# A change to a kernel

A Trainium2 kernel in Tile. Each change is traced through the code before it is run; then its result is given, and at the end why.

## The inputs

From the reference program:

~~~python
D_MODEL = 2048
BATCH = 1
SEQ = 128
DEPTH = 1
DEC_BATCH = 1
DEC_SEQ = 256
PAST_LEN = 128
GRID_W = 64
N_HEADS_A = 16
HEAD_DIM_A = 64
WIDTH_A = N_HEADS_A * HEAD_DIM_A
NA_ROWS = 8
NA_COLS = 16
N_GROUPS_B = 8
GROUP_DIM_B = 128
WIDTH_B = N_GROUPS_B * GROUP_DIM_B
CHUNK = 128
MIX_WIDTH = WIDTH_A + WIDTH_B
IN_WIDTH = 3 * WIDTH_A + 2 * WIDTH_B
D_FF = 5632
N_MOD = 9
EPS = 1e-6
Q_BLOCK = 128
NEG_INF = -1e30
kernel_name = "hybrid_natten_gmlp_macaron_prefix_dit"
_first_inputs = setup_inputs
_narrow_inputs = setup_inputs
~~~

The reference program's inputs, by name, type and shape:

~~~text
x_prompt: float32 [1, 128, 2048]
x_sample: float32 [1, 256, 2048]
cache_k: float32 [1, 1, 128, 16, 64]
cache_v: float32 [1, 1, 128, 16, 64]
c: float32 [1, 2048]
c_ctx: float32 [2048]
w_ada: float32 [1, 2048, 18432]
b_ada: float32 [1, 18432]
ffn1_norm: float32 [1, 2048]
ffn1_w_gate: float32 [1, 2048, 5632]
ffn1_w_up: float32 [1, 2048, 5632]
ffn1_w_down: float32 [1, 5632, 2048]
mix_norm: float32 [1, 2048]
w_in: float32 [1, 2048, 5120]
rpb: float32 [1, 16, 15, 31]
gmlp_norm: float32 [1, 1024]
w_s: float32 [1, 8, 128, 128]
b_s: float32 [1, 8, 128]
out_norm_a: float32 [1, 1024]
out_norm_b: float32 [1, 1024]
w_out: float32 [1, 2048, 2048]
ffn2_norm: float32 [1, 2048]
ffn2_w_gate: float32 [1, 2048, 5632]
ffn2_w_up: float32 [1, 2048, 5632]
ffn2_w_down: float32 [1, 5632, 2048]
final_norm: float32 [2048]
~~~

## The kernel

This version passes the check below. Parts that the changes do not touch are left out, as marked.

~~~python
from collections import deque
from contextlib import ExitStack
import concourse.bass as bass
import concourse.tile as tile
from concourse import mybir
from concourse.masks import make_identity
F32 = mybir.dt.float32
F32R = mybir.dt.float32r
BF16 = mybir.dt.bfloat16
AF = mybir.ActivationFunctionType
ALU = mybir.AluOpType
AX = mybir.AxisListType
P = 128
D = 2048
KT = D // P
T = 384
TC = 128
FF = 5632
NFF = FF // P
NMOD = 9
HD = 64
CW = 512
CK = 4
NRAW = 4
NADA = 2
EPS = 1e-6
GRID_W = 64
WIN = 16
NEG = -1e30
QUARTERS = (6, 6, 6, 4)
G0 = QUARTERS[0]
SEGS = ((0, TC), (TC, T))
TS = T + 2
BLOCKS = ((0, 2), (2, 4), (4, 6), (6, 8), (8, 12), (12, 16))
ADA_UNITS = tuple(((0, k0, k1), (1, k0, k1)) for k0, k1 in BLOCKS) + (tuple((2, k, k + 4) for k in range(0, KT, 4)),)
ADA_AFTER = (1,) * 44
NSEL = 8
C_BADA = 0
C_G1 = C_BADA + NMOD * KT
C_GM = C_G1 + KT
C_G2 = C_GM + KT
C_GF = C_G2 + KT
C_NA = C_GF + KT
C_NB = C_NA + 8
C_NG = C_NB + 8
C_MASK = C_NG + 8
C_SEL = C_MASK + GRID_W
NPAR = C_SEL + NSEL
MIX_ORDER = (("qk", 0), ("v", 0), ("qk", 1), ("v", 1), ("qk", 2), ("qk", 3),
             ("vg", 0), ("u", 0), ("vg", 1), ("u", 1))
def stage_halves(st):
    k0, k1 = BLOCKS[st]
    pairs = [(g, k) for g in range(G0) for k in range(k0, k1)]
    return [pairs[i:i + 2] for i in range(0, len(pairs), 2)]
def plan():
    kinds, pieces = [], []
    wh = 0
    def take_a():
        pieces.append((len(kinds), None))
        kinds.append("A")
    def take_w():
        nonlocal wh
        if wh % 2 == 0:
            kinds.append("W")
            take_w.chunk = len(kinds) - 1
        pieces.append((take_w.chunk, wh % 2))
        wh += 1
    for _ in range(2 * BLOCKS[0][1]):
        take_a()
    for n in ADA_AFTER:
        take_w()
        for _ in range(n):
            take_a()
    for _ in range(sum(len(stage_halves(st)) for st in range(len(BLOCKS))) - len(ADA_AFTER)):
        take_w()
    rest = 4 * (QUARTERS[0] // 2)
    for n in QUARTERS[1:]:
        rest += 4 * n + 4 * (n // 2)
    rest += 4 * len(MIX_ORDER) + 16
    for n in QUARTERS:
        rest += 4 * n + 4 * (n // 2)
    for _ in range(2 * rest):
        take_w()
    return kinds, pieces
class Kernel:
    def __init__(self, ctx, tc, a):
        self.ctx, self.tc, self.nc, self.a = ctx, tc, tc.nc, a
    def setup(self):
        tc, nc, ctx, a = self.tc, self.nc, self.ctx, self.a
        self.main = ctx.enter_context(tc.tile_pool(name="main", bufs=1))
        self.rot = ctx.enter_context(tc.tile_pool(name="rot", bufs=2))
        self.wp = ctx.enter_context(tc.tile_pool(name="wp", bufs=3))
        self.acc = ctx.enter_context(tc.tile_pool(name="acc", bufs=5, space=bass.MemoryType.PSUM))
        self.mp = ctx.enter_context(tc.tile_pool(name="mp", bufs=3, space=bass.MemoryType.PSUM))
        self.dram = ctx.enter_context(tc.tile_pool(name="spill", bufs=1, space=bass.MemoryType.DRAM))
        self.par = self.tile1([P, NPAR], "par")
        nc.sync.dma_start(out=self.par, in_=a["par"])
        self.ones = self.tile1([P, P], "ones")
        nc.vector.memset(self.ones, 1.0 / 1024.0)
# ... lines 100 to 102 left out
        nc.vector.memset(self.eps, EPS)
        xall = self.tile1([P, KT, T], "x")
        self.xall = xall
        self.x = [xall[:, k, :] for k in range(KT)]
        self.hh = self.tile1([P, KT, TS], "hh", F32R)
        self.hl = self.tile1([P, KT, TS], "hl", F32R)
        self.m = [self.tile1([P, KT, 2], f"m{j}") for j in range(NMOD)]
        self.s = self.tile1([P, KT, 2], "s")
        self.kinds, self.pieces = plan()
        self.order = {k: [i for i, x in enumerate(self.kinds) if x == k] for k in "WA"}
        self.issued = {"W": 0, "A": 0}
        self.freed = {"W": 0, "A": 0}
        self.next_split = 0
        self.pos = 0
        self.slot = 0
        self.at = {}
        self.late = True
        self.wide = False
        self.defer = deque()
        self.room = 0
        self.limit = {"W": len(self.kinds), "A": 2 * BLOCKS[0][1]}
        self.raw = {}
        self.split = {}
        self.bg = deque()
    def later(self, slot, fn):
        self.at.setdefault(max(slot, self.slot), []).append(fn)
    def tile1(self, shape, name, dt=F32):
        return self.main.tile(shape, dt, tag=name, name=name)
    def tmp(self, tag, shape=(P, T), pool=None, bufs=None):
        pool = pool or self.rot
        return pool.tile(list(shape), F32, tag=tag, name=tag, bufs=bufs)
    def bank(self, u=0):
        if u == 3 and self.wide:
            return self.misc()
        return self.acc.tile([P, CW], F32, tag="acc", name="acc")
    def misc(self):
        return self.mp.tile([P, CW], F32, tag="mp", name="mp")
    def pump(self):
        nc = self.nc
        room = {"W": self.room, "A": NADA}
        while True:
            can = [self.order[k][n] for k, n in self.issued.items()
                   if n < min(len(self.order[k]), self.freed[k] + room[k], self.limit[k])]
            if not can:
                return
            c = min(can)
            k = self.kinds[c]
            if k == "A":
                raw = self.start.tile([P, CK * CW], F32, tag="rawa", name="rawa", bufs=NADA)
                src = self.a["wada_s"][self.issued[k]]
            else:
                raw = self.wp.tile([P, CK * CW], F32, tag="raw", name="raw", bufs=NRAW)
                src = self.a["ws"][self.issued[k]]
            (nc.gpsimd if k == "A" and self.issued[k] >= 6 else nc.sync).dma_start(out=raw, in_=src)
            self.raw[c] = raw
            self.issued[k] += 1
    def ahead(self):
        nc = self.nc
        while len(self.split) < 3 and self.next_split < len(self.pieces):
            c, half = self.pieces[self.next_split]
            if half is not None:
                if c not in self.raw:
                    break
                src = self.raw[c][:, half * 1024:(half + 1) * 1024]
                hi = self.wp.tile([P, 1024], F32R, tag="whi", name="whi")
                lo = self.wp.tile([P, 1024], F32R, tag="wlo", name="wlo")
                nc.scalar.copy(hi, src)
                nc.vector.tensor_sub(lo, src, hi.bitcast(F32))
                self.split[self.next_split] = (hi, lo)
                if half == 1:
                    self.done(c)
            self.next_split += 1
    def done(self, c):
        del self.raw[c]
        self.freed[self.kinds[c]] += 1
        self.pump()
    def half(self):
        if not self.late or self.pos not in self.split:
            self.ahead()
        c, half = self.pieces[self.pos]
        assert half is not None
        parts = self.split.pop(self.pos)
        self.pos += 1
        for fn in self.at.pop(self.slot, ()):
            fn()
        self.slot += 1
        if self.bg:
            self.bg.popleft()()
        return parts
    def three(self, bank, wh, wl, xh, xl, first, last, n):
        nc = self.nc
        o, xh, xl = bank[:, :n], xh[:, :n], xl[:, :n]
        nc.tensor.matmul(o, lhsT=wl, rhs=xh, start=first, stop=False)
        nc.tensor.matmul(o, lhsT=wh, rhs=xl, start=False, stop=False)
        nc.tensor.matmul(o, lhsT=wh, rhs=xh, start=False, stop=last)
    def prod_w(self, banks, xs, kts, first, last, after=None, n=T):
        hi, lo = self.half()
        for u in range(4):
            for kk, kt in enumerate(kts):
                w0 = kk * CW + u * P
                self.three(banks[u], hi[:, w0:w0 + P], lo[:, w0:w0 + P], *xs(kt),
                           first and kk == 0, last and kk == 1, n)
            if last and after is not None:
                after(u)
    def prod_x(self, banks, xs, kts, first, last, after=None):
        nc = self.nc
        hi, lo = self.half()
# ... lines 210 to 220 left out
    def h_of(self, kt):
        return self.hh[:, kt, :], self.hl[:, kt, :]
    def ada_rows(self):
        nc = self.nc
        ct = self.tmp("ct", (P, KT, 2), bufs=1)
        nc.sync.dma_start(out=ct, in_=self.a["cT"])
        self.csil = self.start.tile([P, KT, 30 + NSEL], F32, tag="csil", name="csil", bufs=1)
        nc.vector.memset(self.csil, 0.0)
        nc.scalar.activation(self.csil[:, :, NSEL - 2:NSEL], ct, AF.Silu)
    def ada_chunk(self):
        nc = self.nc
        c, half = self.pieces[self.pos]
        assert half is None
        self.pos += 1
        unit = self.units[0]
        n = self.ada_n
        self.ada_n += 1
        nk = unit[0][2] - unit[0][1]
        cols = nk * P
        part, kc = n // nk, n % nk
        if n == 0:
            self.ada_bank = self.misc()
        raw = self.raw[c]
        nsub = CK * CW // cols
        w0 = NSEL - 2 - 2 * part
        done = n == nk * len(unit) - 1
        for q in range(nsub):
            r = 32 * (q % 4)
            nc.tensor.matmul(self.ada_bank[r:r + 32, :cols], lhsT=self.csil[:, nsub * kc + q, w0:w0 + 32],
                             rhs=raw[:, q * cols:(q + 1) * cols], start=n == 0 and q < 4,
                             stop=done and q >= nsub - 4, tile_position=(0, r))
        self.done(c)
        if not done:
            return
        sb = self.start.tile([P, CW], F32, tag="adasb", name="adasb", bufs=1)
        nc.vector.tensor_copy(sb[:, :cols], self.ada_bank[:, :cols])
        self.units.popleft()
        self.ada_n = 0
        self.defer.append(lambda: self.ada_unit(sb, unit, nk))
    def ada_unit(self, sb, unit, nk):
        nc = self.nc
        o = self.misc()
        w = 2 * len(unit)
        sel = self.par[:, C_SEL:C_SEL + w]
        for i in range(nk):
            nc.tensor.matmul(o[:, w * i:w * (i + 1)], lhsT=sb[:, i * P:(i + 1) * P], rhs=sel,
                             start=True, stop=True)
        ov = o[:, 0:w * nk].rearrange("p (a b) -> p a b", b=w)
        for part, (j, k0, k1) in enumerate(unit):
            b = self.par[:, C_BADA + j * KT + k0:C_BADA + j * KT + k1]
            nc.vector.tensor_tensor(out=self.m[j][:, k0:k1, :], in0=ov[:, :, 2 * part:2 * part + 2],
                                    in1=b.rearrange("p (a b) -> p a b", b=1).to_broadcast([P, nk, 2]), op=ALU.add)
        if j == 1:
            self.scales(0, C_G1, k0, k1)
            if k1 == KT:
                self.make_h(self.rs, *range(k0, k1))
            else:
                self.shift_cols(k0, k1)
                self.make_raw(*range(k0, k1))
    def settle(self):
        while self.defer:
            self.defer.popleft()()
    def scales(self, j, cg, k0=0, k1=KT):
        nc = self.nc
        g = self.par[:, cg + k0:cg + k1]
        nc.vector.scalar_tensor_tensor(
            out=self.s[:, k0:k1, :], in0=self.m[j + 1][:, k0:k1, :], scalar=1.0,
            in1=g.rearrange("p (a b) -> p a b", b=1).to_broadcast([P, k1 - k0, 2]),
            op0=ALU.add, op1=ALU.mult)
        self.shift = self.m[j]
    def csb_load(self, kh, slot):
        nc = self.nc
        def load():
            self.csb = self.ada.tile([P, 2, 1024], F32, tag="csb", name="csb", bufs=1)
            src = self.a["crow"]
            nc.gpsimd.dma_start(out=self.csb, in_=bass.AP(tensor=src.tensor, offset=src.offset + kh * 1024,
                                                        ap=[[0, P], [D, 2], [1, 1024]]))
        def act():
            nc.scalar.activation(self.csb, self.csb, AF.Silu)
        self.later(slot, load)
        self.later(slot + 2, act)
    def ada_queue(self, seq):
        self.aq = list(seq)
        self.aq_dma = self.aq_done = 0
        self.aw = {}
        self.seen = {}
    def ada_pump(self):
        while self.aq_dma < min(self.aq_done + 3, len(self.aq)):
            j, kt, kh = self.aq[self.aq_dma]
            t = self.ada.tile([P, 1024], F32, tag="adaw", name="adaw", bufs=3)
            self.nc.gpsimd.dma_start(out=t, in_=self.a["wada_t"][j - 2, kt, kh])
            self.aw[self.aq_dma] = t
            self.aq_dma += 1
    def ada_tile(self):
        nc = self.nc
        if self.aq_done >= len(self.aq):
            return
        self.ada_pump()
        j, kt, kh = self.aq[self.aq_done]
        t = self.aw.pop(self.aq_done)
        for v in range(2):
            acc = self.m[j][:, kt, v:v + 1]
            init = acc if (j, kt) in self.seen else self.par[:, C_BADA + j * KT + kt:C_BADA + j * KT + kt + 1]
            scr = self.ada.tile([P, 1024], BF16, tag="scr", name="scr", bufs=1)
            nc.vector.tensor_tensor_reduce(out=scr, in0=t, in1=self.csb[:, v, :], scale=1.0, scalar=init,
                                           op0=ALU.mult, op1=ALU.add, accum_out=acc)
        self.seen[(j, kt)] = True
        self.aq_done += 1
    def half_gate(self, j):
        self.nc.vector.tensor_scalar_mul(self.m[j], self.m[j], 0.5)
    def square(self, src):
        sq = self.tmp("sq", (P, TS))[:, :T]
        self.nc.scalar.square(sq, src)
        return sq
    def square_in(self, ssq, src, first):
        if first:
            self.nc.scalar.square(ssq, src)
        else:
            sq = self.square(src)
            self.nc.vector.tensor_add(ssq, ssq, sq)
    def grown(self, kt, ssq, raw):
        if raw:
            self.raw_hi(kt)
        sq = ssq if kt == 0 else self.square(self.x[kt])
        if kt == 0:
            self.nc.scalar.square(ssq, self.x[kt])
        def rest():
            if raw:
                self.raw_lo(kt)
            if kt:
                self.nc.vector.tensor_add(ssq, ssq, sq)
        self.settle()
        self.defer.append(rest)
    def rstd(self, ssq, width):
        nc = self.nc
        b = self.misc()
        nc.tensor.matmul(b[:, :T], lhsT=self.ones, rhs=ssq, start=True, stop=True)
        f = 1024.0 / width
        y, t, rs = self.tmp("sq", (P, TS))[:, :T], self.tmp("t"), self.tmp("rs")
        nc.scalar.activation(y, b[:, :T], AF.Abs_reciprocal_sqrt, bias=self.eps, scale=f)
        nc.vector.tensor_mul(t, y, y)
        nc.vector.scalar_tensor_tensor(out=t, in0=b[:, :T], scalar=EPS / f, in1=t, op0=ALU.add, op1=ALU.mult)
        nc.vector.tensor_scalar(out=t, in0=t, scalar1=-0.5 * f, scalar2=1.5, op0=ALU.mult, op1=ALU.add)
        nc.vector.tensor_mul(rs, t, y)
        return rs
    def shift_cols(self, k0=0, k1=KT):
        nc = self.nc
        nc.scalar.copy(self.hh[:, k0:k1, T:TS], self.shift[:, k0:k1, :])
        nc.vector.tensor_sub(self.hl[:, k0:k1, T:TS], self.shift[:, k0:k1, :],
                             self.hh.bitcast(F32)[:, k0:k1, T:TS])
    def raw_hi(self, kt):
        nc = self.nc
        for v, (a, b) in enumerate(SEGS):
            nc.scalar.activation(self.hh[:, kt, a:b], self.x[kt][:, a:b], AF.Copy, scale=self.s[:, kt, v:v + 1])
    def raw_lo(self, kt):
        nc = self.nc
        for v, (a, b) in enumerate(SEGS):
            nc.vector.scalar_tensor_tensor(out=self.hl[:, kt, a:b], in0=self.x[kt][:, a:b],
                                           scalar=self.s[:, kt, v:v + 1], in1=self.hh.bitcast(F32)[:, kt, a:b],
                                           op0=ALU.mult, op1=ALU.subtract)
    def make_raw(self, *kts):
        for kt in kts:
            self.raw_hi(kt)
        for kt in kts:
            self.raw_lo(kt)
    def make_h(self, rs, *kts):
        nc = self.nc
        hf = self.hh.bitcast(F32)
        for k in range(0, len(kts), 2):
            pair = [(kt, self.tmp("t")) for kt in kts[k:k + 2]]
            for kt, t in pair:
                for v, (a, b) in enumerate(SEGS):
                    nc.vector.scalar_tensor_tensor(out=t[:, a:b], in0=self.x[kt][:, a:b],
                                                   scalar=self.s[:, kt, v:v + 1], in1=rs[:, a:b],
                                                   op0=ALU.mult, op1=ALU.mult)
            for kt, t in pair:
                for v, (a, b) in enumerate(SEGS):
                    nc.scalar.activation(self.hh[:, kt, a:b], t[:, a:b], AF.Identity,
                                         bias=self.shift[:, kt, v:v + 1])
            for kt, t in pair:
                for v, (a, b) in enumerate(SEGS):
                    nc.vector.scalar_tensor_tensor(out=self.hl[:, kt, a:b], in0=t[:, a:b],
                                                   scalar=self.shift[:, kt, v:v + 1], in1=hf[:, kt, a:b],
                                                   op0=ALU.add, op1=ALU.subtract)
    def raw_out(self, src, rs):
        nc = self.nc
        t = self.tmp("t")
        nc.vector.tensor_mul(t, src[:, :T], rs)
        c = self.tmp("c", (P, 2))
        nc.vector.tensor_copy(c, src[:, T:TS])
        return t, c
    def glu(self, gi, u, src, rs=None, c=None):
        nc = self.nc
        f = 2 * gi + u // 2
        t = src
        if rs is not None:
            t, c = self.raw_out(src, rs)
        if u % 2 == 0:
            self.sil = self.ffn.tile([P, T], F32, tag="sil", name="sil", bufs=2)
            if c is None:
                nc.scalar.activation(self.sil, t, AF.Silu)
                return
            for v, (a, b) in enumerate(SEGS):
                nc.scalar.activation(self.sil[:, a:b], t[:, a:b], AF.Silu, bias=c[:, v:v + 1])
            return
        g = self.tmp("t")
        if c is None:
            nc.vector.tensor_mul(g, self.sil, t)
        else:
            for v, (a, b) in enumerate(SEGS):
                nc.vector.scalar_tensor_tensor(out=g[:, a:b], in0=t[:, a:b], scalar=c[:, v:v + 1],
                                               in1=self.sil[:, a:b], op0=ALU.add, op1=ALU.mult)
        gh, gl = self.gh[f][:, :T], self.gl[f][:, :T]
        nc.scalar.copy(gh, g)
        nc.vector.tensor_sub(gl, g, gh.bitcast(F32))
    def first_group(self, ssq, after):
        banks = [self.bank(u) for u in range(4)]
        rs = None
        for hf in range(8):
            self.prod_w(banks, self.h_of, (2 * hf, 2 * hf + 1), hf == 0, hf == 7,
                        lambda u: after(u, banks[u], rs), n=TS)
            if hf == 2:
                rs = self.rstd(ssq, float(D))
            if hf >= 4:
                self.make_h(rs, 2 * hf - 8, 2 * hf - 7)
        for i in range(4):
            self.later(self.slot + i, lambda kt=8 + 2 * i: self.make_h(rs, kt, kt + 1))
    def group_gu(self, gi):
        banks = [self.bank(u) for u in range(4)]
        for hf in range(8):
            self.prod_w(banks, self.h_of, (2 * hf, 2 * hf + 1), hf == 0, hf == 7,
                        lambda u: self.glu(gi, u, banks[u][:, :T]))
    def add_x(self, kt, src, gate):
        nc = self.nc
        for v, (a, b) in enumerate(SEGS):
            nc.vector.scalar_tensor_tensor(out=self.x[kt][:, a:b], in0=src[:, a:b], scalar=gate[:, kt, v:v + 1],
                                           in1=self.x[kt][:, a:b], op0=ALU.mult, op1=ALU.add)
    def down(self, ng, gate, ssq, raw=False):
        nch = ng // 2
        g_of = lambda f: (self.gh[f], self.gl[f])
        if raw:
            self.shift_cols()
        for dg in range(4):
            banks = [self.bank(u) for u in range(4)]
            def after(u):
                kt = 4 * dg + u
                self.add_x(kt, banks[u], gate)
                if ssq is not None:
                    self.grown(kt, ssq, raw)
            for hf in range(2 * nch):
                self.prod_w(banks, g_of, (2 * hf, 2 * hf + 1), hf == 0, hf == 2 * nch - 1, after)
            self.settle()
    def open_ffn(self, st):
        self.ffn = st.enter_context(self.tc.tile_pool(name="ffn", bufs=1))
    def g_tile(self, f):
        self.gh[f] = self.ffn.tile([P, TS], F32R, tag=f"gh{f}", name=f"gh{f}")
        self.gl[f] = self.ffn.tile([P, TS], F32R, tag=f"gl{f}", name=f"gl{f}")
    def g_tiles(self):
        self.gh, self.gl = {}, {}
        for f in range(2 * G0):
            self.g_tile(f)
    def first_quarter_staged(self):
        nc = self.nc
        parts = {}
        last = len(BLOCKS) - 1
        def after(st, g, u, bank):
            f = 2 * g + u // 2
            src = bank[:, :TS]
            if st == 0:
                tag = ("gh", "gl")[u % 2] + str(f)
                parts[f, u % 2] = self.ffn.tile([P, TS], F32, tag=tag, name="part_" + tag)
                if u % 2:
                    nc.vector.tensor_copy(parts[f, u % 2], src)
                else:
                    nc.scalar.copy(parts[f, u % 2], src)
                return
            part = parts[f, u % 2]
            if st < last:
                nc.vector.tensor_add(part, part, src)
                if st == last - 1:
                    nc.vector.tensor_mul(part[:, :T], part[:, :T], self.rs)
                return
            tot = self.tmp("sq", (P, TS))
            nc.vector.tensor_add(tot[:, :T], part[:, :T], src[:, :T])
            c = self.tmp("c", (P, 2))
            nc.vector.tensor_copy(c, part[:, T:TS])
            if u % 2 == 1:
                self.g_tile(f)
            self.glu(g, u, tot[:, :T], c=c)
        slot = 0
        banks = {}
        for st, (k0, k1) in enumerate(BLOCKS):
            for pairs in stage_halves(st):
                hi, lo = self.half()
                order = [(kk, u) for kk in range(2) for u in range(4)]
                if k1 - k0 > 1:
                    order.sort(key=lambda o: o[1])
                for kk, u in order:
                    g, kt = pairs[kk]
                    if kt == k0:
                        banks[g, u] = self.bank(u)
                    w0 = kk * CW + u * P
                    self.three(banks[g, u], hi[:, w0:w0 + P], lo[:, w0:w0 + P], *self.h_of(kt),
                               kt == k0, kt == k1 - 1, TS if st < last else T)
                    if kt == k1 - 1:
                        after(st, g, u, banks.pop((g, u)))
                self.ahead()
                self.settle()
                for _ in range(ADA_AFTER[slot] if slot < len(ADA_AFTER) else 0):
                    self.ada_chunk()
                slot += 1
    def open_mix(self, st):
        self.mix = st.enter_context(self.tc.tile_pool(name="mix", bufs=1))
    def mt(self, tag, shape, bufs=1):
        return self.mix.tile(list(shape), F32, tag=tag, name=tag, bufs=bufs)
    def group_qk(self, i, ssq=None):
        nc = self.nc
        qt = self.mt("qT", (P, 2, T), 2)
        kt_ = self.mt("kT", (P, 2, CW), 2)
        self.qT[i], self.kT[i] = qt, kt_
        nc.sync.dma_start(out=kt_[:, :, T:CW], in_=self.a["ckT"][:, 2 * i:2 * i + 2, :])
        def after(u, bank, rs=None):
            if rs is None:
                if u < 2:
                    nc.scalar.mul(qt[:, u, :], bank[:, :T], HD ** -0.5)
                else:
                    nc.vector.tensor_copy(kt_[:, u - 2, 0:T], bank[:, :T])
                return
            t, c = self.raw_out(bank, rs)
            if u < 2:
                nc.vector.tensor_scalar_mul(c, c, HD ** -0.5)
            for v, (a, b) in enumerate(SEGS):
                nc.scalar.activation(qt[:, u, a:b] if u < 2 else kt_[:, u - 2, a:b], t[:, a:b], AF.Identity,
                                     bias=c[:, v:v + 1], scale=HD ** -0.5 if u < 2 else 1.0)
# ... lines 555 to 569 left out
        banks = [self.bank() for _ in range(3)]
        def after(tt):
            for e in range(2):
                nc.scalar.copy(vs[e][:, tt, :], banks[tt][:, 256 * e:256 * (e + 1)])
# ... lines 574 to 578 left out
    def att_bias(self, pair, e):
        nc = self.nc
        mask = self.par[:, C_MASK:C_MASK + GRID_W].rearrange("p (a b) -> p a b", a=1).to_broadcast([P, 8, GRID_W])
        b = self.mt("bias", (P, 2, 256), 3)
        nc.sync.dma_start(out=b, in_=self.a["bias"][2 * pair + e])
        bv = b.rearrange("p a (r k) -> p (a r) k", k=GRID_W)
        nc.gpsimd.tensor_tensor(out=bv, in0=bv, in1=mask, op=ALU.add)
        self.bias[(pair, e)] = b
# ... lines 587 to 594 left out
        bias = self.bias.pop((pair, e))
# ... lines 596 to 646 left out
    def att_ct(self):
        nc = self.nc
        pt = self.mt("pTc", (P, 2, TC), 2)
        b = self.misc()
        for e in range(2):
            nc.tensor.transpose(b[:, e * TC:(e + 1) * TC], self.SC[:, e, :], self.ident)
        nc.vector.tensor_copy(pt, b[:, 0:2 * TC].rearrange("p (a b) -> p a b", a=2))
        self.PTC = pt
# ... lines 655 to 671 left out
    def queue_att(self, i):
        for pr in range(2):
            self.bg += [lambda pr=pr: self.att_s(i, pr, 0), lambda pr=pr: self.att_s(i, pr, 1),
                        lambda pr=pr: self.att_c(i, pr), lambda: self.att_t(0), lambda: self.att_t(1),
                        self.att_ct, lambda pr=pr: self.att_v(i, pr)]
    def group_vg(self, j):
        nc = self.nc
        vg = self.mt("vg", (P, 3, CW), 1)
        banks = [self.bank() for _ in range(3)]
        st = self.mt("st", (P, 2, 12), 2)
        def after(tt):
            nc.scalar.activation(vg[:, tt, :], banks[tt], AF.Gelu_apprx_tanh)
            for g in range(4):
                sq = self.tmp("sq", (P, TS))
                seg = vg[:, tt, g * P:(g + 1) * P]
                nc.vector.tensor_tensor_reduce(out=sq[:, 0:P], in0=seg, in1=seg, scale=1.0, scalar=0.0,
                                               op0=ALU.mult, op1=ALU.add,
                                               accum_out=st[:, 0, 4 * tt + g:4 * tt + g + 1])
        for hf in range(8):
            self.prod_x(banks, self.h_of, (2 * hf, 2 * hf + 1), hf == 0, hf == 7, after)
        def norm():
            v, y, t = (self.mt(n, (P, 12), 2) for n in ("n0", "n1", "n2"))
            nc.scalar.activation(y, st[:, 0, :], AF.Abs_reciprocal_sqrt, bias=self.eps, scale=1.0 / P)
            nc.vector.tensor_scalar(out=v, in0=st[:, 0, :], scalar1=1.0 / P, scalar2=EPS, op0=ALU.mult, op1=ALU.add)
            nc.vector.tensor_mul(t, y, y)
            nc.vector.scalar_tensor_tensor(out=t, in0=v, scalar=-0.5, in1=t, op0=ALU.mult, op1=ALU.mult)
            nc.vector.scalar_tensor_tensor(out=st[:, 1, :], in0=t, scalar=1.5, in1=y, op0=ALU.add, op1=ALU.mult)
            for tt in range(3):
                for g in range(4):
                    seg = vg[:, tt, g * P:(g + 1) * P]
                    nc.vector.tensor_scalar_mul(seg, seg, st[:, 1, 4 * tt + g:4 * tt + g + 1])
        def gate(g):
            gg = 4 * j + g
            b = self.misc()
# ... lines 706 to 714 left out
        for g in range(4):
            self.later(self.slot + 3 + g, lambda g=g: gate(g))
    def group_u(self, j, late):
        nc = self.nc
        banks = [self.bank(u) for u in range(4)]
        if j == 0:
            self.ssb = self.tmp("ssq")
        def after(u):
            gg = 4 * j + u
            t = self.tmp("t")
            nc.scalar.activation(t, banks[u][:, :T], AF.Gelu_apprx_tanh)
            nc.vector.tensor_mul(self.x[8 + gg], self.x[8 + gg], t)
            self.square_in(self.ssb, self.x[8 + gg], gg == 0)
        for hf in range(8):
            self.prod_w(banks, self.h_of, (2 * hf, 2 * hf + 1), hf == 0, hf == 7, after)
            late(hf)
    def out_h(self, rs, *kts):
        nc = self.nc
        ts = [(kt, self.tmp("t"), self.par[:, C_NA + kt:C_NA + kt + 1]) for kt in kts]
        for kt, t, g in ts:
            nc.vector.tensor_mul(t, self.x[kt], rs)
        for kt, t, g in ts:
            nc.scalar.activation(self.hh[:, kt, :T], t, AF.Copy, scale=g)
        for kt, t, g in ts:
            nc.vector.scalar_tensor_tensor(out=self.hl[:, kt, :T], in0=t, scalar=g,
                                           in1=self.hh.bitcast(F32)[:, kt, :T],
                                           op0=ALU.mult, op1=ALU.subtract)
    def mixer(self, ssq):
        nc, a = self.nc, self.a
        self.qT, self.kT, self.V, self.S, self.PT, self.bias = {}, {}, {}, {}, {}, {}
        self.wsT = self.mt("wsT", (P, 8, P))
        nc.sync.dma_start(out=self.wsT, in_=a["wsT"])
        self.bs = self.mt("bs", (P, 8, P))
        src = a["bs"]
        nc.sync.dma_start(out=self.bs, in_=bass.AP(tensor=src.tensor, offset=src.offset, ap=[[0, P], [P, 8], [1, P]]))
        keep = self.dram.tile([P, KT, T], F32, tag="keep", name="keep")
        self.later(self.slot + 12, lambda: nc.sync.dma_start(out=keep, in_=self.xall))
        self.att_bias(0, 0)
        self.att_bias(0, 1)
        self.ssa = self.tmp("ssq")
        have = set()
        for kind, j in MIX_ORDER:
            if kind == "qk":
                self.group_qk(j, ssq if j == 0 else None)
                have.add(("qk", j))
            elif kind == "v":
                self.group_v(j)
                have |= {("v", 2 * j), ("v", 2 * j + 1)}
            elif kind == "vg":
                self.group_vg(j)
            else:
                def late(hf):
                    if j == 0:
                        return
                    if hf == 2:
                        assert not self.bg
                        self.rsa = self.rstd(self.ssa, 1024.0)
                    if hf in (3, 4, 5, 6):
                        self.out_h(self.rsa, 2 * hf - 6, 2 * hf - 5)
                self.group_u(j, late)
            for i in range(4):
                if ("qk", i) in have and ("v", i) in have and ("att", i) not in have:
                    have.add(("att", i))
                    self.queue_att(i)
        self.keep = keep
    def mixer_tail(self, hf):
        if hf == 0:
            self.rsb = self.rstd(self.ssb, 1024.0)
        elif hf < 3:
            for kt in (4 + 4 * hf, 6 + 4 * hf):
                self.out_h(self.rsb, kt, kt + 1)
            if hf == 2:
                for k in range(0, KT, 4):
                    self.nc.sync.dma_start(out=self.xall[:, k:k + 4, :], in_=self.keep[:, k:k + 4, :])
    def w_out(self, gate, ssq):
        self.shift_cols()
        for dg in range(4):
            banks = [self.bank(u) for u in range(4)]
            def after(u):
                kt = 4 * dg + u
                self.add_x(kt, banks[u], gate)
                self.grown(kt, ssq, False)
            for hf in range(8):
                self.prod_w(banks, self.h_of, (2 * hf, 2 * hf + 1), hf == 0, hf == 7, after)
                if dg == 0:
                    self.mixer_tail(hf)
                if dg == 3 and hf != 6:
                    self.make_raw(*(range(2 * hf, 2 * hf + 2) if hf < 6 else range(12, 16)))
            self.settle()
    def spread(self, runs, first, end):
        gap = 4
        gaps = [0 if kh is None else gap for _, kh in runs]
        slots = [sl for sl in range(first, end) if sl not in self.ends]
        width = (len(slots) - sum(gaps)) / sum(n for n, _ in runs)
        pos = 0.0
        for (n, kh), g in zip(runs, gaps):
            if kh is not None:
                self.csb_load(kh, slots[int(pos) + 1])
            pos += g
            for i in range(n):
                self.later(slots[int(pos + i * width)], self.ada_tile)
            pos += n * width
    def run(self):
        nc, a = self.nc, self.a
        self.setup()
        first = sum(len(stage_halves(st)) for st in range(len(BLOCKS)))
        groups = [QUARTERS[0]] * 4
        for n in QUARTERS[1:]:
            groups += [8] * n + [n] * 4
        groups += [8] * (len(MIX_ORDER) + 4)
        for n in QUARTERS:
            groups += [8] * n + [n] * 4
        self.ends = set()
        for n in groups:
            first += n
            self.ends.add(first - 1)
        self.ada_n = 0
        self.units = deque(ADA_UNITS)
        with ExitStack() as st:
            self.open_ffn(st)
            st0 = ExitStack()
            self.start = st0.enter_context(self.tc.tile_pool(name="start", bufs=1))
            self.ada_rows()
            self.pump()
            xin = lambda k, n=4: nc.sync.dma_start(out=self.xall[:, k:k + n, :], in_=a["xT"][:, k:k + n, :])
            xin(0, 2)
            self.gh, self.gl = {}, {}
            for _ in range(2 * BLOCKS[0][1]):
                self.ada_chunk()
            self.settle()
            self.room = 2
            self.limit["A"] = len(self.kinds)
            self.pump()
            xin(2, 2)
            self.later(8, lambda: setattr(self, "room", NRAW))
            ssq = self.tmp("ssq")
            def squares(k):
                for kt in range(k, k + 4):
                    self.square_in(ssq, self.x[kt], kt == 0)
            def norm():
                self.rs = self.rstd(ssq, float(D))
            for k, sl in ((4, 6), (8, 12), (12, 18)):
                self.later(sl, lambda k=k: xin(k))
            for k, sl in ((0, 9), (4, 12), (8, 16), (12, 22)):
                self.later(sl, lambda k=k: squares(k))
            self.later(24, norm)
            self.first_quarter_staged()
            self.late = False
            self.wide = True
            st0.close()
            self.ada = st.enter_context(self.tc.tile_pool(name="ada", bufs=1))
            one = [(j, k) for j in (3, 4) for k in range(KT)]
            two = [(j, k) for j in (5, 6, 7) for k in range(KT)]
            self.ada_queue([(j, k, 0) for j, k in one] + [(j, k, 1) for j, k in one + two]
                           + [(j, k, 0) for j, k in two])
            self.half_gate(2)
            for kt in range(0, BLOCKS[-1][0], 2):
                self.later(self.slot + kt, lambda kt=kt: self.make_h(self.rs, kt, kt + 1))
            end = self.slot + 2 * (4 * sum(QUARTERS[1:]) + 2 * sum(QUARTERS[:3]))
            self.spread(((32, 0), (80, 1), (48, 0)), self.slot + 12, end)
            self.down(QUARTERS[0], self.m[2], None)
            for qi, n in enumerate(QUARTERS[1:]):
                for g in range(n):
                    self.group_gu(g)
                lastq = qi == len(QUARTERS) - 2
                if lastq:
                    self.scales(3, C_GM)
                    ssq = self.tmp("ssq")
                self.down(n, self.m[2], ssq if lastq else None, raw=lastq)
            assert self.aq_done == len(self.aq) and not self.at
        with ExitStack() as st:
            self.open_mix(st)
            self.wide = False
            self.mixer(ssq)
            self.wide = True
        ssq = self.tmp("ssq")
        self.scales(6, C_G2)
        with ExitStack() as st:
            self.ada = st.enter_context(self.tc.tile_pool(name="ada", bufs=1))
            self.ada_queue([(8, k, 0) for k in range(KT)] + [(8, k, 1) for k in range(KT)])
            self.spread(((11, 0),), self.slot + 5, self.slot + 24)
            self.spread(((5, None), (16, 1)), self.slot + 44, self.slot + 77)
            self.later(self.slot + 77, lambda: self.half_gate(8))
            self.w_out(self.m[5], ssq)
            self.open_ffn(st)
            self.g_tiles()
            for qi, n in enumerate(QUARTERS):
                for g in range(n):
                    if qi == 0 and g == 0:
                        self.first_group(ssq, lambda u, bank, rs: self.glu(0, u, bank, rs))
                    else:
                        self.group_gu(g)
                lastq = qi == len(QUARTERS) - 1
                if lastq:
                    ssq = self.tmp("ssq")
                    nc.scalar.activation(self.tmp("c", (P, 2))[:, 0:1], self.eps, AF.Abs_reciprocal_sqrt)
                self.down(n, self.m[8], ssq if lastq else None)
            rs = self.rstd(ssq, float(D))
            for k, n in ((0, 1), (1, 1)) + tuple((k, 2) for k in range(2, KT, 2)):
                for kt in range(k, k + n):
                    nc.vector.scalar_tensor_tensor(out=self.x[kt], in0=self.x[kt],
                                                   scalar=self.par[:, C_GF + kt:C_GF + kt + 1],
                                                   in1=rs, op0=ALU.mult, op1=ALU.mult)
                nc.sync.dma_start(out=a["out_y"][:, k:k + n, :], in_=self.xall[:, k:k + n, :])
def chunks(w, cols):
    import numpy as np
    parts = np.concatenate([w[:, c] for c in cols], axis=1)
    r, n = parts.shape
    k = CK * CW // n
    return parts.reshape(r // (k * P), k, P, n).transpose(0, 2, 1, 3).reshape(r // (k * P), P, CK * CW)
def layout(i):
# ... lines 926 to 928 left out
    def cols(v, n):
        return v.reshape(n, P).T
    qi = np.arange(P) % GRID_W
    ki = np.arange(GRID_W)
    start = np.clip(qi - WIN // 2, 0, GRID_W - WIN)
    inside = (ki[None, :] >= start[:, None]) & (ki[None, :] < start[:, None] + WIN)
    mask = np.where(inside, 0.0, NEG).astype(f32)
    sel = (np.arange(P)[:, None] % 32 == np.arange(NSEL)[None, :]).astype(f32)
# ... lines 937 to 941 left out
    xT = x.T.reshape(KT, P, T).transpose(1, 0, 2)
# ... lines 943 to 946 left out
    for j, k0, k1 in (part for unit in ADA_UNITS for part in unit):
# ... lines 948 to 950 left out
    def gu(n, gi):
        cs = []
        for ff in (2 * gi, 2 * gi + 1):
            for w in ("w_gate", "w_up"):
                cs.append(f[f"{n}_{w}"][0][:, ff * P:(ff + 1) * P])
        return chunks(np.concatenate(cs, axis=1), [slice(0, CW)])
    def ffn(n, staged):
        res = []
        g0 = 0
        wd = f[f"{n}_w_down"][0]
        for qi_, ng in enumerate(QUARTERS):
# ... lines 962 to 984 left out
    for dg in range(4):
# ... lines 986 to 991 left out
    bias = np.empty((16, P, 2, 4, GRID_W), f32)
# ... lines 993 to 996 left out
    bias = bias.reshape(16, P, 2, 256)
# ... lines 998 to 1003 left out
_OUTS = {"out_y": (P, KT, T), "out_k": (P, 8, TC), "out_v": (TC, 1024)}
def kernel(**inputs):
# ... lines 1006 to 1011 left out
    for name, v in arrays.items():
        args[name] = nc.dram_tensor(name, v.shape, mybir.dt.from_np(v.dtype), kind="ExternalInput").ap()
    for name, shape in _OUTS.items():
        args[name] = nc.dram_tensor(name, shape, F32, kind="ExternalOutput").ap()
# ... lines 1016 to 1027 left out
~~~

## The check

Each version is built for the chip and then run in the instruction-level simulator with its race detector on. The run must end, and the outputs must be finite and agree with the reference within bounds. A version can fail by a data race, a semaphore race, a deadlock, NaN or inf, wrong values, a read of memory that it has not written, or a refusal by the build. The simulator fills memory that was never written with NaN and refuses most reads of bytes that still belong to an earlier tile. Tile gives a tile its slot at its first write; tiles of one tag take their slots in the order in which the code first writes them, while other ready work may be reordered; a deadlock over slots is found when the kernel is built. The race detector takes semaphore waits and drains, with what follows from them, as order. Queue order serves between TensorE's matmuls and transposes, except in the row-tile case below; on another engine it does not order a compute instruction's write after an earlier compute instruction's read, whatever the distance. It also counts as data races, when nothing orders them, two engines on one PSUM bank and 32-partition quadrant, reads included; two matmuls from different row tiles of one tiling mode into one bank and quadrant; and two Pool instructions in which different Q7 cores both read or both write the same 16 partitions, the cores being counted from each operand's start partition. A wait on an engine's compute instruction covers its earlier compute instructions. Most reads of SBUF or PSUM bytes last written under another tensor's name are refused, padding included.

## Change 1, to the kernel above

~~~diff
--- before.py
+++ after.py
@@ -21,7 +21,8 @@
 HD = 64
 CW = 512
 CK = 4
-NRAW = 4
+NRAW = 3
+NWP = 4
 NADA = 2
 EPS = 1e-6
 GRID_W = 64
@@ -32,9 +33,13 @@
 SEGS = ((0, TC), (TC, T))
 TS = T + 2
 BLOCKS = ((0, 2), (2, 4), (4, 6), (6, 8), (8, 12), (12, 16))
-ADA_UNITS = tuple(((0, k0, k1), (1, k0, k1)) for k0, k1 in BLOCKS) + (tuple((2, k, k + 4) for k in range(0, KT, 4)),)
-ADA_AFTER = (1,) * 44
-NSEL = 8
+NPE = 16
+ADA_UNITS = tuple(((0, k0, k1), (1, k0, k1)) for k0, k1 in BLOCKS) + ((tuple((2, k, k + 4) for k in range(0, NPE, 4)),) if NPE else ())
+ADA_AFTER = (1,) * (28 + NPE)
+NSEL = 4
+LATE = 36
+NREST = 11
+SP = (4, 248, 0, 5)
 C_BADA = 0
 C_G1 = C_BADA + NMOD * KT
 C_GM = C_G1 + KT
@@ -89,7 +94,7 @@
         tc, nc, ctx, a = self.tc, self.nc, self.ctx, self.a
         self.main = ctx.enter_context(tc.tile_pool(name="main", bufs=1))
         self.rot = ctx.enter_context(tc.tile_pool(name="rot", bufs=2))
-        self.wp = ctx.enter_context(tc.tile_pool(name="wp", bufs=3))
+        self.wp = ctx.enter_context(tc.tile_pool(name="wp", bufs=NWP))
         self.acc = ctx.enter_context(tc.tile_pool(name="acc", bufs=5, space=bass.MemoryType.PSUM))
         self.mp = ctx.enter_context(tc.tile_pool(name="mp", bufs=3, space=bass.MemoryType.PSUM))
         self.dram = ctx.enter_context(tc.tile_pool(name="spill", bufs=1, space=bass.MemoryType.DRAM))
@@ -124,6 +129,7 @@
         self.raw = {}
         self.split = {}
         self.bg = deque()
+        self.lag = None
     def later(self, slot, fn):
         self.at.setdefault(max(slot, self.slot), []).append(fn)
     def tile1(self, shape, name, dt=F32):
@@ -158,7 +164,7 @@
             self.issued[k] += 1
     def ahead(self):
         nc = self.nc
-        while len(self.split) < 3 and self.next_split < len(self.pieces):
+        while len(self.split) < NWP and self.next_split < len(self.pieces):
             c, half = self.pieces[self.next_split]
             if half is not None:
                 if c not in self.raw:
@@ -179,6 +185,7 @@
     def half(self):
         if not self.late or self.pos not in self.split:
             self.ahead()
+        self.lagged()
         c, half = self.pieces[self.pos]
         assert half is not None
         parts = self.split.pop(self.pos)
@@ -273,7 +280,8 @@
         if j == 1:
             self.scales(0, C_G1, k0, k1)
             if k1 == KT:
-                self.make_h(self.rs, *range(k0, k1))
+                for i in range(k1 - k0):
+                    self.later(self.slot + 2 * i, lambda kt=k0 + i: self.make_h(self.rs, kt))
             else:
                 self.shift_cols(k0, k1)
                 self.make_raw(*range(k0, k1))
@@ -299,11 +307,12 @@
             nc.scalar.activation(self.csb, self.csb, AF.Silu)
         self.later(slot, load)
         self.later(slot + 2, act)
-    def ada_queue(self, seq):
+    def ada_queue(self, seq, more=False):
         self.aq = list(seq)
         self.aq_dma = self.aq_done = 0
         self.aw = {}
-        self.seen = {}
+        if not more:
+            self.seen = {}
     def ada_pump(self):
         while self.aq_dma < min(self.aq_done + 3, len(self.aq)):
             j, kt, kh = self.aq[self.aq_dma]
@@ -416,6 +425,7 @@
         if rs is not None:
             t, c = self.raw_out(src, rs)
         if u % 2 == 0:
+            self.lagged()
             self.sil = self.ffn.tile([P, T], F32, tag="sil", name="sil", bufs=2)
             if c is None:
                 nc.scalar.activation(self.sil, t, AF.Silu)
@@ -423,7 +433,7 @@
             for v, (a, b) in enumerate(SEGS):
                 nc.scalar.activation(self.sil[:, a:b], t[:, a:b], AF.Silu, bias=c[:, v:v + 1])
             return
-        g = self.tmp("t")
+        g = self.tmp("g", pool=self.ffn, bufs=1)
         if c is None:
             nc.vector.tensor_mul(g, self.sil, t)
         else:
@@ -432,7 +442,11 @@
                                                in1=self.sil[:, a:b], op0=ALU.add, op1=ALU.mult)
         gh, gl = self.gh[f][:, :T], self.gl[f][:, :T]
         nc.scalar.copy(gh, g)
-        nc.vector.tensor_sub(gl, g, gh.bitcast(F32))
+        self.lag = lambda: nc.vector.tensor_sub(gl, g, gh.bitcast(F32))
+    def lagged(self):
+        if self.lag is not None:
+            self.lag()
+            self.lag = None
     def first_group(self, ssq, after):
         banks = [self.bank(u) for u in range(4)]
         rs = None
@@ -455,7 +469,31 @@
         for v, (a, b) in enumerate(SEGS):
             nc.vector.scalar_tensor_tensor(out=self.x[kt][:, a:b], in0=src[:, a:b], scalar=gate[:, kt, v:v + 1],
                                            in1=self.x[kt][:, a:b], op0=ALU.mult, op1=ALU.add)
-    def down(self, ng, gate, ssq, raw=False):
+    def put_y(self, kt, src, first):
+        if first:
+            self.nc.scalar.copy(self.x[kt], src[:, :T])
+        else:
+            self.nc.vector.tensor_add(self.x[kt], self.x[kt], src[:, :T])
+    def join(self, ng, src, gate):
+        free = range(2 * ng, 2 * G0)
+        tiles = {}
+        def load(kt):
+            f = free[kt // 2 % len(free)]
+            t = self.ffn.tile([P, TS], F32, tag=("gh", "gl")[kt % 2] + str(f), name="xo")
+            self.nc.sync.dma_start(out=t[:, :T], in_=src[:, kt, :])
+            tiles[kt] = t
+        def add(kt):
+            t = tiles.pop(kt)
+            for v, (a, b) in enumerate(SEGS):
+                self.nc.scalar.mul(self.x[kt][:, a:b], self.x[kt][:, a:b], gate[:, kt, v:v + 1])
+            self.nc.vector.tensor_add(self.x[kt], self.x[kt], t[:, :T])
+            if kt + 2 * len(free) < KT:
+                load(kt + 2 * len(free))
+        for kt in range(2 * len(free)):
+            self.later(self.slot, lambda kt=kt: load(kt))
+        for kt in range(KT):
+            self.later(self.slot + 8 + 3 * kt // 2, lambda kt=kt: add(kt))
+    def down(self, ng, gate, ssq, raw=False, first=False):
         nch = ng // 2
         g_of = lambda f: (self.gh[f], self.gl[f])
         if raw:
@@ -464,8 +502,10 @@
             banks = [self.bank(u) for u in range(4)]
             def after(u):
                 kt = 4 * dg + u
-                self.add_x(kt, banks[u], gate)
-                if ssq is not None:
+                if ssq is None:
+                    self.put_y(kt, banks[u], first)
+                else:
+                    self.add_x(kt, banks[u], gate)
                     self.grown(kt, ssq, raw)
             for hf in range(2 * nch):
                 self.prod_w(banks, g_of, (2 * hf, 2 * hf + 1), hf == 0, hf == 2 * nch - 1, after)
@@ -499,14 +539,14 @@
                 nc.vector.tensor_add(part, part, src)
                 if st == last - 1:
                     nc.vector.tensor_mul(part[:, :T], part[:, :T], self.rs)
+                    for v, (a, b) in enumerate(SEGS):
+                        nc.scalar.activation(part[:, a:b], part[:, a:b], AF.Identity, bias=part[:, T + v:T + v + 1])
                 return
-            tot = self.tmp("sq", (P, TS))
-            nc.vector.tensor_add(tot[:, :T], part[:, :T], src[:, :T])
-            c = self.tmp("c", (P, 2))
-            nc.vector.tensor_copy(c, part[:, T:TS])
+            tot = self.tmp("sq", (P, TS))[:, :T]
+            nc.vector.tensor_add(tot, part[:, :T], src[:, :T])
             if u % 2 == 1:
                 self.g_tile(f)
-            self.glu(g, u, tot[:, :T], c=c)
+            self.glu(g, u, tot)
         slot = 0
         banks = {}
         for st, (k0, k1) in enumerate(BLOCKS):
@@ -524,7 +564,8 @@
                                kt == k0, kt == k1 - 1, TS if st < last else T)
                     if kt == k1 - 1:
                         after(st, g, u, banks.pop((g, u)))
-                self.ahead()
+                if slot < LATE:
+                    self.ahead()
                 self.settle()
                 for _ in range(ADA_AFTER[slot] if slot < len(ADA_AFTER) else 0):
                     self.ada_chunk()
@@ -787,8 +828,10 @@
                 for k in range(0, KT, 4):
                     self.nc.sync.dma_start(out=self.xall[:, k:k + 4, :], in_=self.keep[:, k:k + 4, :])
     def w_out(self, gate, ssq):
-        self.shift_cols()
         for dg in range(4):
+            if dg == 3:
+                self.scales(6, C_G2)
+                self.shift_cols()
             banks = [self.bank(u) for u in range(4)]
             def after(u):
                 kt = 4 * dg + u
@@ -801,6 +844,7 @@
                 if dg == 3 and hf != 6:
                     self.make_raw(*(range(2 * hf, 2 * hf + 2) if hf < 6 else range(12, 16)))
             self.settle()
+            self.nc.sync.dma_start(out=self.keep[:, 4 * dg:4 * dg + 4, :], in_=self.xall[:, 4 * dg:4 * dg + 4, :])
     def spread(self, runs, first, end):
         gap = 4
         gaps = [0 if kh is None else gap for _, kh in runs]
@@ -858,25 +902,36 @@
             for k, sl in ((0, 9), (4, 12), (8, 16), (12, 22)):
                 self.later(sl, lambda k=k: squares(k))
             self.later(24, norm)
+            one = [(2, k) for k in range(NPE, KT)] + [(j, k) for j in (3, 4) for k in range(KT)]
+            two = [(j, k) for j in (5, 6, 7) for k in range(KT)]
+            nrest = NREST
+            self.ada_queue([(j, k, 0) for j, k in one] + [(j, k, 1) for j, k in one + two]
+                           + [(j, k, 0) for j, k in two[:-nrest]])
+            def switch():
+                assert not self.units
+                st0.close()
+                self.ada = st.enter_context(self.tc.tile_pool(name="ada", bufs=1))
+                self.wide = True
+            self.later(31 + NPE, switch)
+            n1, n2, n3, n4 = SP
+            self.spread(((n1, 0),), 46, 58)
+            self.spread(((len(one) - n1, None), (len(one + two), 1), (len(two) - nrest - n3 - n4, 0)), 58, n2)
+            if n3:
+                self.spread(((n3, None),), n2, 249)
+            if n4:
+                self.spread(((n4, None),), 249, 264)
+            self.later(LATE, lambda: setattr(self, "late", False))
             self.first_quarter_staged()
-            self.late = False
-            self.wide = True
-            st0.close()
-            self.ada = st.enter_context(self.tc.tile_pool(name="ada", bufs=1))
-            one = [(j, k) for j in (3, 4) for k in range(KT)]
-            two = [(j, k) for j in (5, 6, 7) for k in range(KT)]
-            self.ada_queue([(j, k, 0) for j, k in one] + [(j, k, 1) for j, k in one + two]
-                           + [(j, k, 0) for j, k in two])
-            self.half_gate(2)
             for kt in range(0, BLOCKS[-1][0], 2):
                 self.later(self.slot + kt, lambda kt=kt: self.make_h(self.rs, kt, kt + 1))
-            end = self.slot + 2 * (4 * sum(QUARTERS[1:]) + 2 * sum(QUARTERS[:3]))
-            self.spread(((32, 0), (80, 1), (48, 0)), self.slot + 12, end)
-            self.down(QUARTERS[0], self.m[2], None)
+            self.down(QUARTERS[0], self.m[2], None, first=True)
             for qi, n in enumerate(QUARTERS[1:]):
+                lastq = qi == len(QUARTERS) - 2
+                if lastq:
+                    self.half_gate(2)
+                    self.join(n, a["xT"], self.m[2])
                 for g in range(n):
                     self.group_gu(g)
-                lastq = qi == len(QUARTERS) - 2
                 if lastq:
                     self.scales(3, C_GM)
                     ssq = self.tmp("ssq")
@@ -888,17 +943,19 @@
             self.mixer(ssq)
             self.wide = True
         ssq = self.tmp("ssq")
-        self.scales(6, C_G2)
         with ExitStack() as st:
             self.ada = st.enter_context(self.tc.tile_pool(name="ada", bufs=1))
+            self.ada_queue([(j, k, 0) for j, k in two[-nrest:]], True)
+            self.spread(((nrest, 0),), self.slot + 1, self.slot + 24)
+            self.w_out(self.m[5], ssq)
             self.ada_queue([(8, k, 0) for k in range(KT)] + [(8, k, 1) for k in range(KT)])
-            self.spread(((11, 0),), self.slot + 5, self.slot + 24)
-            self.spread(((5, None), (16, 1)), self.slot + 44, self.slot + 77)
-            self.later(self.slot + 77, lambda: self.half_gate(8))
-            self.w_out(self.m[5], ssq)
+            self.spread(((16, 0), (16, 1)), self.slot + 12, self.slot + 150)
             self.open_ffn(st)
             self.g_tiles()
             for qi, n in enumerate(QUARTERS):
+                if qi == len(QUARTERS) - 1:
+                    self.half_gate(8)
+                    self.join(n, self.keep, self.m[8])
                 for g in range(n):
                     if qi == 0 and g == 0:
                         self.first_group(ssq, lambda u, bank, rs: self.glu(0, u, bank, rs))
@@ -908,7 +965,7 @@
                 if lastq:
                     ssq = self.tmp("ssq")
                     nc.scalar.activation(self.tmp("c", (P, 2))[:, 0:1], self.eps, AF.Abs_reciprocal_sqrt)
-                self.down(n, self.m[8], ssq if lastq else None)
+                self.down(n, self.m[8], ssq if lastq else None, first=qi == 0)
             rs = self.rstd(ssq, float(D))
             for k, n in ((0, 1), (1, 1)) + tuple((k, 2) for k in range(2, KT, 2)):
                 for kt in range(k, k + n):
~~~

### Trace

1. The diff in order:
   - Constants: `NRAW` 4→3, `NWP = 4`, `NPE = 16`; `ADA_UNITS` and `ADA_AFTER` rewritten through `NPE`; `NSEL` 8→4; `LATE`, `NREST`, `SP` new.
   - `setup`, `ahead`: tags `whi`/`wlo` get 4 buffers, and `ahead` splits up to 4.
   - `half`, `glu`, `lagged`: the `gl` subtraction is postponed; `g` is a one-buffer tag of pool `ffn`.
   - `ada_unit`: the last block's `make_h` goes to later slots.
   - `ada_queue`: `more` keeps `seen`.
   - `put_y`, `join`, `down`: x holds the raw sum from quarter 0; the residual returns through spare `gh`/`gl` tags.
   - `first_quarter_staged`: shift bias is added into `part`; `ahead` is limited to slots below `LATE`.
   - `w_out`: `scales`/`shift_cols` move to dg 3; x is stored to `keep`.
   - `run`: `switch` closes pool `start` at a slot; the spreads, queues and `half_gate` calls move.

2. Weight buffers. `raw` loses one tile of 2048 fp32 per partition, 8 KiB. `whi` and `wlo` gain one each of 1024 fp32, 4 KiB each, so the sum is unchanged. `g` adds 384×4 = 1536 bytes. The total cannot be formed with `setup` partly left out.

3. The new `ADA_UNITS`. The last element is `((tuple((2, k, k + 4) for k in range(0, NPE, 4)),) if NPE else ())`. With `NPE = 16` the range is 0, 4, 8, 12. The outer parentheses hold one tuple, so this is one unit of four parts: (2,0,4), (2,4,8), (2,8,12), (2,12,16). It equals the unit before the change. `ADA_AFTER` is `(1,) * 44`, also as before.

4. Chunk counts. A unit takes nk·len(unit) chunks: 2·2 = 4 for each of the first four, 4·2 = 8 for the next two, 4·4 = 16 for the last, in all 48. Four are run by `for _ in range(2 * BLOCKS[0][1])`, and 44 by the slots. The units end after slots 3, 7, 11, 19 and 27, and the four-part unit occupies slots 28 to 43. The counts agree.

5. Does `NSEL = 4` still serve `ada_chunk`? The line is `w0 = NSEL - 2 - 2 * part`. For a two-part unit, w0 is 2 and 0. `csil` is `[P, KT, 30 + NSEL]`, 34 columns, with the values at 2:4. Slices 2:34 and 0:32 both fit, and place the two values at output rows 0,1 and 2,3. The first six units close.

6. The four-part unit has nk = 4 and `part, kc = n // nk, n % nk`. At n = 0..3, w0 = 2; at n = 4..7, w0 = 0; at n = 8, slot 36, part = 2 and w0 = 4 − 2 − 4 = −2; at n = 12, part = 3 and w0 = −4. The operand becomes `self.csil[:, nsub * kc + q, -2:30]`, later `-4:28`. Under the NumPy-like indexing of an access pattern, −2 means column 32, and 32:30 is empty; −4 means 30, and 30:28 is empty. The stationary operand then has no columns while the output `self.ada_bank[r:r + 32, :cols]` has 32 partitions. Before the change `NSEL = 8` gave 6, 4, 2, 0, never negative.

7. Could a negative start be taken as a raw offset instead? Then −2:30 would begin two elements before row `nsub * kc + q`. At kc = 0, q = 0 that lies before the start of `csil`, outside the tile. For other rows it would read the zero tail of the preceding row and happen to give the wanted placement. So this reading alone does not settle the case, and the selector must be checked too.

8. The selector in `ada_unit`: `w = 2 * len(unit)` is 8 for this unit, and `sel = self.par[:, C_SEL:C_SEL + w]`. `C_SEL` is the last field, with `NPAR = C_SEL + NSEL`, so only 4 columns exist. The host's `sel` is also built with `np.arange(NSEL)`, 4 columns. The slice asks for 8. If refused, the build stops; if clamped to 4, `o[:, w * i:w * (i + 1)]` has 8 columns against a moving operand of 4, a shape mismatch for a matmul that computes `lhsT.T @ rhs`. Thus a second, independent refusal stands behind step 6. Nothing in the printed lines widens `par`. `ada_unit` for this unit is reached through `settle` at slot 44.

9. Remaining places, briefly. `switch` runs at slot 47, after the deferred unit of slot 43 has been settled at 44, and `assert not self.units` would hold. `csb_load` uses `self.ada` at slot 47 or later, and `switch` was queued first in that list. That order closes it.

10. `put_y(first=True)` overwrites x[0..3] at the sixth half of `down`. The `make_h` calls for kt 0 to 3 run at +0 and +2, those for 4 to 7 by +6 (overwritten at the 12th half), and those for 8 to 11 by +10 (18th half). The last four were queued inside the staged quarter. Tile tracks the resulting read-then-write dependencies, so no stale order arises.

11. `join(4, ...)`: `free` is range(8, 12), so eight tiles in `gh8..gl11`; quarter 3 uses f 0..7 only. Each load fills `t[:, :T]` and only that is read. The last add is at slot +8+22 = +30, inside the 32 slots of four `group_gu` calls. It closes.

12. `lagged` is called in every `half` and before the next `sil`, so each `gl` is written before `down` reads it, and `g` with one buffer is read by the pending subtraction before the next pair writes it. `ahead` precedes `lagged` within `half` but touches other tags. It closes.

13. Lines left out in `setup`, `layout` and others are not needed: the widths of `csil`, `par` and `sel` are all printed.

14. Weighing: the certain fault is `NSEL = 4` beside a unit of four parts, met while the kernel is traced, at slot 36 with an empty or negative slice, and otherwise at the selector matmul with 8 columns against 4. Tracing comes before any simulation, so no race or value can be met first. The forecast is that the build refuses the kernel. A raw, unchecked reading of the slice, giving an out-of-bounds access, is the less likely alternative.

Verdict before the run: the build refuses it (chance of passing: 3 in 100).

### Result

The version was refused by the build.

~~~text
AssertionError: matmul output partition dimension mismatch: expected 0 (lhsT free dimension), but got 32
  line 1077, in kernel: k.run()
  line 924, in run: self.first_quarter_staged()
  line 571, in first_quarter_staged: self.ada_chunk()
  line 256, in ada_chunk: nc.tensor.matmul(self.ada_bank[r:r + 32, :cols], lhsT=self.csil[:, nsub * kc + q, w0:w0 + 32],
~~~

## Trying a fix

Step 6 found it: the 0 is the lhsT width of the empty slice starting at w0 = -2, the 32 the rows of `self.ada_bank[r:r + 32, :cols]`. Widening `NSEL` to two columns per part also cures step 8's selector, which mending `w0` alone would not.

~~~diff
--- before.py
+++ after.py
@@ -37,5 +37,5 @@
 ADA_UNITS = tuple(((0, k0, k1), (1, k0, k1)) for k0, k1 in BLOCKS) + ((tuple((2, k, k + 4) for k in range(0, NPE, 4)),) if NPE else ())
 ADA_AFTER = (1,) * (28 + NPE)
-NSEL = 4
+NSEL = 2 * max(len(unit) for unit in ADA_UNITS)
 LATE = 36
 NREST = 11
~~~

The longest unit has four parts, so `NSEL` is 8; w0 runs 6, 4, 2, 0 and the selector gets its 8 columns. `csil` grows by 256 bytes, yet pool `start` stays smaller than `ada`, and `par` pads to 1216 bytes either way. The queue counts close, 149 tiles before the mixer. The new risk is a hidden fault or a space total: the printed tiles come within about 1 KiB of 208 KiB. Chance of passing: 82 in 100.

The patched version passed the check.

The run confirms that the four-part unit's matmuls now build and that queue counts, space and outputs hold; the patched version was not run on a chip. The patch cures the fault for the check: every selector slice has its full width. It gives up only the smaller `NSEL`, which is 8 again. `csil`, `par` and the host's `sel` follow the constant, so no other place needs mending.

## Why change 1 failed

In a matmul without a `perf_mode`, the output partitions must equal the free size of the stationary operand, the `lhsT free dimension` of the message. `csil` must therefore be sliced inside its columns for every part of the longest unit, and `w0 = NSEL - 2 - 2 * part` stays at 0 or above only if `NSEL` is at least twice the number of parts. Before the change `NSEL = 8` did just that for four parts.

On a chip. The build refuses this version, so no program exists and nothing reaches a chip.

The trace in hindsight. The forecast was right, and step 6 decided it. The result settles step 7's doubt: the negative start was taken as a column counted from the end, and not as a raw offset. How step 8's selector slice would have been treated with 4 columns stays open: the failing build stopped in `ada_chunk` before it, and the patched version has 8. Step 2 left the space total open because `setup` is partly left out; the patched version passed, so its tiles fit.

To carry over. When a constant that sizes a padded operand or selector is reduced, recompute every slice start and width derived from it for the longest unit still in the table, and look for negative starts and widths past the field.
